# A change to a kernel

A Trainium2 kernel in Tile. Each change is traced through the code before it is run; then its result is given, and at the end why.

## The inputs

From the reference program:

~~~python
D_MODEL = 1024
BATCH = 1
SEQ = 256
DEPTH = 1
GRID_W = 64
CTX_LEN = 256
HEAD_DIM = 64
ATT_HEADS = 8
ATT_KV_HEADS = 2
ATT_GROUPS = ATT_HEADS // ATT_KV_HEADS
ATT_DIM = ATT_HEADS * HEAD_DIM
KV_DIM = ATT_KV_HEADS * HEAD_DIM
WINDOW = 128
BLOCK = 128
ROPE_BASE = 10000.0
ATT_SCALE = HEAD_DIM ** -0.5
NEG_INF = -1e30
RWKV_HEADS = 8
RWKV_DIM = RWKV_HEADS * HEAD_DIM
DECAY_LORA = 64
ICL_LORA = 64
GATE_LORA = 128
GN_EPS = 64e-5
N_EXPERTS = 32
TOP_K = 4
D_EXPERT = D_MODEL
SWIGLU_LIMIT = 7.0
SWIGLU_ALPHA = 1.702
MOE_BLOCK = 128
RMS_EPS = 1e-6
ATT_COLS = ATT_DIM + 2 * KV_DIM
RWKV_SIZES = (RWKV_DIM, RWKV_DIM, RWKV_DIM, DECAY_LORA, DECAY_LORA, ICL_LORA, ICL_LORA, GATE_LORA)
RWKV_COLS = sum(RWKV_SIZES)
RWKV_OFFSETS = tuple(int(o) for o in np.cumsum(RWKV_SIZES)[:-1])
GATE_COLS = 2 * D_MODEL
PROJ_COLS = ATT_COLS + RWKV_COLS + GATE_COLS
F32 = jnp.float32
kernel_name = 'hybrid_gqa_rwkv7_moe_diffusion_layer'
~~~

The reference program's inputs, by name, type and shape:

~~~text
x: float32 [1, 256, 1024]
c: float32 [1, 1024]
ctx: float32 [1, 256, 1024]
c_ctx: float32 [1024]
w_ada: float32 [1, 1024, 6144]
b_ada: float32 [1, 6144]
g_pre_mix: float32 [1, 1024]
g_post_mix: float32 [1, 1024]
g_pre_ffn: float32 [1, 1024]
g_post_ffn: float32 [1, 1024]
w_in: float32 [1, 1024, 4736]
b_in: float32 [1, 4736]
mu_prev: float32 [1, 1920]
mu_next: float32 [1, 1920]
att_sinks: float32 [1, 8]
w0_f: float32 [1, 512]
w0_b: float32 [1, 512]
w2_f: float32 [1, 64, 512]
w2_b: float32 [1, 64, 512]
a0_f: float32 [1, 512]
a0_b: float32 [1, 512]
a2_f: float32 [1, 64, 512]
a2_b: float32 [1, 64, 512]
g2: float32 [1, 128, 512]
k_k: float32 [1, 512]
k_a: float32 [1, 512]
r_k: float32 [1, 8, 64]
ln_x_w: float32 [1, 512]
ln_x_b: float32 [1, 512]
w_up_att: float32 [1, 512, 1024]
w_up_rwkv: float32 [1, 512, 1024]
w_out: float32 [1, 1024, 1024]
w_router: float32 [1, 1024, 32]
b_router: float32 [1, 32]
w_gate_up: float32 [1, 32, 1024, 2048]
b_gate_up: float32 [1, 32, 2048]
w_down: float32 [1, 32, 1024, 1024]
b_down: float32 [1, 32, 1024]
~~~

## The kernel

This version passes the check below. Parts that the changes do not touch are left out, as marked.

~~~python
import math
from contextlib import ExitStack
import concourse.bass as bass
import concourse.tile as tile
from concourse import mybir
from concourse._compat import with_exitstack
F32 = mybir.dt.float32
F32R = mybir.dt.float32r
I32 = mybir.dt.int32
AF = mybir.ActivationFunctionType
ALU = mybir.AluOpType
PSUM = bass.MemoryType.PSUM
AX = mybir.AxisListType
D = 1024
T = 256
NE = 32
HD = 64
ATT_SCALE = HD ** -0.5
GN_EPS = 64e-5
RMS_EPS = 1e-6
LIMIT = 7.0
ALPHA = 1.702
EH = math.exp(-0.5)
SLOT = 64
K0, WL, AL, V0, KA, VA, R0, GL, Q0, G0 = 0, 4, 5, 6, 10, 11, 12, 16, 17, 21
NT_IN = 37
ENG = ("PE", "DVE", "Activation", "Pool")
FILL = dict(k0=2.91, k1=2.86, k=1.75, f0=5.3, f1=5.0, i0=0.7, j=0.5, j1=2.88, c1=2.0, c2=2.04, c3=2.4, d1=1.5, d2=2.58, c4=2.1, g=4.49)
_PC = {}
def _layout():
    o = 0
    for name, n in (("c", 16), ("bada", 16), ("gpre", 8), ("rb", 17), ("mup", 17), ("mun", 17),
                    ("qb", 4), ("kb", 2), ("w0", 8), ("a0", 8), ("kk", 4), ("ka", 4), ("rk", 4),
                    ("lnw", 4), ("lnb", 4), ("gb", 16)):
        _PC[name] = (o, n)
        o += n
    return o
NPC = _layout()
CO = {}
def _clayout():
    o = 0
    for name, n in (("bones", 128), ("cen", 128), ("rot", 128), ("cos", 256), ("sin", 256),
                    ("am0", 128), ("am1", 128), ("sm0", 128), ("sm1", 128), ("scan", 256), ("hb", 128)):
        CO[name] = (o, n)
        o += n
    o = 2048
    for name, n in (("ident", 128), ("one", 2), ("sel", 2), ("tri", 128)):
        CO[name] = (o, n)
        o += n
    return o
NCO = _clayout()
@with_exitstack
def kernel_body(ctx: ExitStack, tc: tile.TileContext, A, out, dbg=None, stop=None):
    nc = tc.nc
    PE, V, S, G = nc.tensor, nc.vector, nc.scalar, nc.gpsimd
    dma = nc.sync.dma_start
    def mm(o, lhsT, rhs, start=True, stop=True):
        PE.matmul(o, lhsT, rhs, start=start, stop=stop)
    def show(name, ap):
        if dbg is not None and name in dbg:
            dma(dbg[name], ap)
    psum = ctx.enter_context(tc.tile_pool(name="psum", bufs=1, space=PSUM))
    heap = ctx.enter_context(tc.tile_pool(name="heap", bufs=1))
    work = ctx.enter_context(tc.tile_pool(name="work", bufs=1))
    keep = ctx.enter_context(tc.tile_pool(name="keep", bufs=1))
    dram = ctx.enter_context(tc.tile_pool(name="dram", bufs=1, space=bass.MemoryType.DRAM))
    banks = {"pm": 4, "pf": 2, "pa": 2}
    works = {"wz": 4, "we": 5}
    def view(t, shape, p0=0):
        n = 1
        for d in shape[1:]:
            n *= d
        v = t[p0:p0 + shape[0], 0:n]
        if len(shape) == 3:
            v = v.rearrange("p (a b) -> p a b", b=shape[2])
        elif len(shape) == 4:
            v = v.rearrange("p (a b c) -> p a b c", b=shape[2], c=shape[3])
        return v
    def bank(tag, shape=(128, 512)):
        return view(psum.tile([128, 512], F32, tag=tag, name=tag, bufs=banks[tag]), shape)
    def U(slot, name, shape=(128, 2048)):
        return view(heap.tile([128, 2048], F32, tag="u" + slot, name=name), shape)
    def W(tag, name, shape):
        return view(work.tile([128, 520], F32, tag=tag, name=name, bufs=works[tag]), shape)
    def small(name, n, bufs=2):
        return work.tile([128, n], F32, tag=name, name=name, bufs=bufs)
    def split_hi(eng, hi, src):
        if eng is S:
            S.activation(hi.bitcast(F32R), src, AF.Copy)
        else:
            eng.tensor_copy(hi.bitcast(F32R), src)
    def split_lo(eng, lo, src, hi):
        eng.tensor_tensor(lo.bitcast(F32R), src, hi, op=ALU.subtract)
    def mm3(o, lhsT, rhs, start=True, stop=True):
        (ah, al_), (bh, bl) = ([t.bitcast(F32R) for t in q] for q in (lhsT, rhs))
        mm(o, ah, bl, start, False)
        mm(o, ah, bh, False, False)
        mm(o, al_, bh, False, stop)
    cst2 = keep.tile([128, 132], F32, name="cst2")
    pc = keep.tile([128, NPC], F32, name="pc")
# ... lines 101 to 116 left out
    def C(name, a=0, b=None):
        o, n = CO[name]
        t = cst
        if o >= 2048:
            t, o = cst2, o - 2048
        return t[:, o + a:o + (n if b is None else b)]
    def P(name, i=0, n=None):
        o, m = _PC[name]
        return pc[:, o + i:o + i + (1 if n is None else n)]
    ident = C("ident")
    silu = keep.tile([128, 8, 2], F32, name="silu")
    cT = keep.tile([128, 8, 32], F32, name="cT")
    G.memset(cT, 0.0)
    cv = P("c", 0, 16).rearrange("p (k r) -> p k r", r=2)
    S.activation(silu, cv, AF.Tanh, scale=0.5)
    V.tensor_scalar(silu, silu, 1.0, 0.5, op0=ALU.add, op1=ALU.mult)
    S.activation(small("ss", 2, 4)[:, 0:1], silu[:, 0, 0:1], AF.Sqrt)
    V.tensor_tensor(cT[:, :, 0:2], silu, cv, op=ALU.mult)
    def rms_scale(src, slot):
        junk = U(slot, "junk", (128, D))
        ss = small("ss", 2, 4)[:, 0:1]
        S.activation(junk, src, AF.Square, accum_out=ss)
        V.tensor_scalar(ss, ss, 1.0 / D, RMS_EPS, op0=ALU.mult, op1=ALU.add)
        S.activation(ss, ss, AF.Sqrt)
        V.reciprocal(ss, ss)
        return ss
    def mean_scale(ss):
        V.tensor_tensor(ss[:, 0:1], ss[:, 0:1], ss[:, 1:2], op=ALU.add)
        V.tensor_scalar(ss[:, 0:1], ss[:, 0:1], 1.0 / D, RMS_EPS, op0=ALU.mult, op1=ALU.add)
        S.activation(ss[:, 0:1], ss[:, 0:1], AF.Sqrt)
        V.reciprocal(ss[:, 0:1], ss[:, 0:1])
    hraw = [U(f"j{r}", "hraw", (128, 8, 256)) for r in range(2)]
    hT = [[U(f"h{2 * r + q}", f"h{r}{q}", (128, 8, 256)) for q in range(2)] for r in range(2)]
    region = ExitStack()
    region.enter_context(tc.manual_schedule(engines={mybir.EngineType.PE}))
    for i in range(4):
        rs = rms_scale(xin[i], "a5")
        V.tensor_scalar(xin[i], xin[i], rs, None, op0=ALU.mult)
    wm = bank("pa", (32, 256))
    for _ in range(14):
        mm(wm, cT[:, 0], cT.rearrange("p k r -> p (k r)"))
    def transposes(ks):
        for k in ks:
            tp = bank("pm", (128, 4, 128))
            for i in range(4):
                PE.transpose(tp[:, i, :], xin[i][:, k * 128:(k + 1) * 128], ident)
            tpv = tp.rearrange("p (r a) b -> p r (a b)", r=2)
            for r in (1, 0):
                if k % 2:
                    S.activation(hraw[r][:, k], tpv[:, r], AF.Copy)
                else:
                    V.tensor_copy(hraw[r][:, k], tpv[:, r])
    mod = keep.tile([128, 2, 8, 2], F32, name="mod")
# ... lines 170 to 181 left out
        ks = slice(2 * q, 2 * q + 2)
# ... lines 183 to 199 left out
    def prep(ti):
        if ti in win or ti >= NT_IN:
            return
        n = len(win)
        raw = raws[min(n // 2, 2)][:, n % 2]
        dma(raw, A["win"][ti])
        slot = ("w0", "w1", "a6", "a2", "q0", "a5", "x1")[n] if n < 7 else ("w0", "w1")[(n - 7) % 2]
        t = U(slot, "win", (128, 2, 1024))
        split_hi(S, t[:, 0], raw)
        split_lo((G, G, V, V, G, V)[n] if n < 6 else (G, V)[n % 2], t[:, 1], raw, t[:, 0])
        win[ti] = [t[:, q].rearrange("p (k c) -> p k c", c=128) for q in range(2)]
    def proj(ti, n, ps, ks):
        prep(ti)
        for k in ks:
            for r in range(n // 256):
                mm3(ps[:, r * 256:r * 256 + 256], [w[:, k] for w in win[ti]], [h[:, k] for h in hT[r]],
                    k == 0 and r == 0, k == 7 and r == n // 256 - 1)
        if 7 in ks:
            for t in range(ti + 1, ti + 4):
                if ti > 5:
                    prep(t)
    streams = []
    debt = [0.0]
    def fill(us):
        debt[0] = max(debt[0], 0.0) + us if debt[0] > 0 else debt[0] + us
        while debt[0] > 0 and streams:
            try:
                debt[0] -= next(streams[0])
            except StopIteration:
                streams.pop(0)
    def proj_g(ti, n, out, tag="pf"):
        ps = bank(tag, (128, n))
        step = 1024 // n
        for k in range(0, 8, step):
            proj(ti, n, ps, range(k, k + step))
            yield 1.35
        out.append(ps)
# ... lines 237 to 256 left out
    dpc = keep.tile([128, 66], F32, name="dpc")
# ... lines 258 to 268 left out
    hgb = keep.tile([128, 16], F32, name="hgb")
    V.tensor_scalar(hgb, P("gb", 0, 16), 0.5, None, op0=ALU.mult)
    sinks = keep.tile([128, 8], F32, name="sinks")
    dma(sinks, A["sinks"].partition_broadcast(128))
    def shifted_g(ti, n, dst):
        o = []
        yield from proj_g(ti, n, o)
        shifted(ti, n, dst, o[0])
    def shifted(ti, n, dst, ps):
        ns = n // 256
        zp = W("wz", "zp", (128, 2, 258))
        G.memset(zp[:, 0:ns, 0:258:257], 0.0)
        u = W("wz", "zu", (128, 512))
        psv = ps.rearrange("p (s t) -> p s t", t=256)
        uv = u[:, 0:n].rearrange("p (s t) -> p s t", t=256)
        S.activation(zp[:, 0:ns, 1:257], psv, AF.Identity, bias=P("rb", ti))
        S.activation(uv, psv, AF.Identity, bias=bc0[:, ti:ti + 1], scale=c0[:, ti:ti + 1])
        V.scalar_tensor_tensor(uv, zp[:, 0:ns, 0:256], P("mup", ti), uv, op0=ALU.mult, op1=ALU.add)
        V.scalar_tensor_tensor(dst.rearrange("p (s t) -> p s t", t=256), zp[:, 0:ns, 2:258], P("mun", ti), uv,
                               op0=ALU.mult, op1=ALU.add)
    dr_mod = dram.tile([4, 1024], F32, name="drmod")
# ... lines 290 to 315 left out
        V.tensor_tensor(mbg[0], ps, mbg[0], op=ALU.add)
# ... lines 317 to 324 left out
    def ada_first():
        for k in range(8):
            yield from ada_tile(0, k, ("b0", "b1", "j0", "j1", "x0", "s1")[k % 6])
    def mix(a, b):
        todo = [a, b]
        while todo:
            for g in list(todo):
                try:
                    yield next(g)
                except StopIteration:
                    todo.remove(g)
    def chain_of(*gs):
        for g in gs:
            yield from g
# ... lines 339 to 369 left out
    LCP = keep.tile([128, 4, 2, 8], F32, name="LCP")
    LCl = keep.tile([64, 2, 8, 8], F32, name="LCl")
# ... lines 372 to 374 left out
    dr_ch = dram.tile([2, 4, 128, 4, 448], F32, name="drch")
    dr_m = [dram.tile([2, 64, 8, 4, 64], F32, name=f"dm{s}") for s in range(2)]
    nfeat = [0]
    late = []
    def chunks(t):
        return t.rearrange("p (c t) -> p c t", t=64)
    def feat(s, j, d):
# ... lines 382 to 400 left out
        E = W("we", "E", (128, 520))
# ... lines 402 to 404 left out
        S.activation(Ei, chunks(cb), AF.Exp, scale=-1.0)
        n = 4 - s
        G.tensor_copy(LCP[:, j, d, 4 * s + 1:4 * s + 1 + n], Ee[:, 0:n, 64] if d == 0 else Ee[:, ::-1, 0][:, 0:n])
        S.activation(kfac, ti, AF.Identity, scale=hka[:, j:j + 1], bias=oka[:, j:j + 1])
# ... lines 409 to 469 left out
    vt = view(qkv[:, 1536:2048], (128, 4, 128))
    def rope(raw, dst):
        ps = bank("pf", (128, 256))
        mm(ps, C("rot"), raw)
        t = W("wz", "rt", (128, 256))
        V.tensor_tensor(t, ps, C("sin"), op=ALU.mult)
        G.tensor_tensor(dst, raw, C("cos"), op=ALU.mult)
        V.tensor_tensor(dst, dst, t, op=ALU.add)
# ... lines 478 to 481 left out
        S.activation(kraw, o[0], AF.Identity, bias=P("kb"))
        yield from proj_g(VA, 512, o)
        vraw = W("wz", "vraw", (128, 512))
        S.activation(vraw, o[1], AF.Identity, bias=P("kb", 1))
# ... lines 486 to 493 left out
    def att_queries():
        raw = []
        for j in range(5):
            if j < 4:
                o = []
                yield from proj_g(Q0 + j, 256, o)
                qraw = W("wz", "qraw", (128, 256))
                S.activation(qraw, o[0], AF.Identity, bias=qb8[:, j:j + 1], scale=ATT_SCALE)
                raw.append(qraw)
            if j > 0:
                rope(raw[j - 1], qT[:, j - 1, :])
                yield 0.4
    def last_state(s):
        a, b = (5 * s, 5 + 3 * s)
        for par in range(2):
            G.tensor_copy(LCl[:, :, par:8:2, a:b].rearrange("p d j c -> p j d c"),
                          LCP[par * 64:par * 64 + 64, :, :, a:b])
    def gate_low():
        yield from shifted_g(GL, 256, gl)
        S.activation(gl, gl, AF.Tanh, scale=0.5)
        V.tensor_scalar(gl, gl, 0.5, 0.5, op0=ALU.mult, op1=ALU.add)
    gates = [[(kf, nkk)[i // 4][:, i % 4, 256 - 256 * b:512 - 256 * b] for i in range(8)] for b in range(2)]
    def gate(b, i):
        o = []
        yield from proj_g(G0 + 8 * b + i, 256, o)
        sg = gates[b][i]
        S.activation(sg, o[0], AF.Tanh, bias=hgb[:, 8 * b + i:8 * b + i + 1], scale=0.5)
        G.tensor_scalar(sg, sg, 0.5, 0.5, op0=ALU.mult, op1=ALU.add)
# ... lines 522 to 535 left out
    def token_values(s, slot):
        cb0 = 4 - 4 * s
        xu = U(slot, f"xu{s}", (128, 8, 4, 64))
        for c2 in range(2):
            ps = bank("pm", (128, 4, 128))
            for j in range(4):
                PE.transpose(ps[:, j, :], vf[:, j, (cb0 + 2 * c2) * 64:(cb0 + 2 * c2 + 2) * 64], ident)
            for e in range(2):
                S.activation(xu[64:128, :, 2 * c2 + e, :],
                             ps[e * 64:e * 64 + 64].rearrange("p j (h v) -> p (j h) v", h=2), AF.Copy)
        return xu
# ... lines 547 to 569 left out
    dr_x = [dram.tile([2, 128, 32, 32], F32, name=f"dx{s}") for s in range(2)]
    def join(s, t1, t2):
# ... lines 572 to 584 left out
        Z = [W("we", "Z", (128, 16, 32)) for _ in range(2)]
# ... lines 586 to 648 left out
        def states(g):
            xn = bank("pm", (128, 4, 64))
            for q in range(4):
                for d in range(2):
                    mm(xn[rows[d], q, :], fac(d, 4 * g + q)[1], xu[:, 4 * g + q, cs[d], :])
            return xn
        def write(g, xn):
            tile_n, cols_n = nxt
            for d in range(2):
                dst = tile_n[0:64, groups[g], cols_n[d], :]
                if ex[d] is not None:
                    V.tensor_tensor(dst, xn[rows[d]], ex[d][:, groups[g]], op=ALU.add)
                elif d == 0:
                    V.tensor_copy(dst, xn[rows[d]])
                else:
                    S.activation(dst, xn[rows[d]], AF.Copy)
        def sums(g):
            for d in range(2):
                for h in range(4 * g, 4 * g + 4):
                    j, par = divmod(h, 2)
                    pr = rows[par]
                    _, _, rside, r = fac(d, h)
                    mm(yp[pr, d, j, :], xs[pr, d, j, :], r, True, False)
                    mm(yp[pr, d, j, :], xu[:, h, cs[d], :], rside, False, True)
# ... lines 673 to 702 left out
    def gate_rwkv():
        for j in range(4):
            ps = bank("pm", (128, 256))
            mm(ps, lora[:, 2, j * 128:(j + 1) * 128], gl)
            S.activation(ggate[:, j], ps, AF.Copy, scale=P("lnw", j))
            V.scalar_tensor_tensor(bonv[:, j], bonv[:, j], P("lnb", j), ps, op0=ALU.add, op1=ALU.mult)
    def parts(t, *ns):
        o = 0
        for n in ns:
            yield t[:, o:o + n]
            o += n
# ... lines 714 to 738 left out
        def turn(pb):
            pt, pT = view(pb[:, 0:1024], (128, 2, 512)), view(pb[:, 1024:2048], (128, 2, 4, 128))
            for g in range(2):
                ps = bank("pa", (128, 4, 128))
                for kc in range(4):
                    PE.transpose(ps[:, kc, :], pt[:, g, kc * 128:(kc + 1) * 128], ident)
                S.activation(pT[:, g], ps, AF.Copy)
        def values(u, pb):
            qt, j = divmod(u, 4)
            pT = view(pb[:, 1024:2048], (128, 2, 4, 128))
            ps = bank("pa", (128, 128))
            for kc in range(4):
                for g in range(2):
                    mm(ps[rows[g]], vt[:, kc, rows[g]], pT[:, g, kc], kc == 0, kc == 3)
            ts = slice(qt * 128, qt * 128 + 128)
            split_hi(S, attT[:, 0, j, ts], ps)
            split_lo(V, attT[:, 1, j, ts], ps, attT[:, 0, j, ts])
# ... lines 756 to 766 left out
    inv1 = inverse(1, U("j0", "Mu"), U("j1", "Xi"))
    join0 = join(0, U("h2", "Tt0"), U("h3", "Nt"))
    next(join0)
    next(inv1)
    for q in late:
        dma(*q)
    xu0 = token_values(0, "x1")
    streams.append(mix(attention(), chain_of(*[gate(1, i) for i in range(8)])))
    fill(FILL["i0"] / 2)
# ... lines 776 to 778 left out
    def fac0(i):
        return lambda d, h: (sc0[d][:, h, (i, 3 - i)[d], :], bkt0[d][:, h, (i, 3 - i)[d], :], None, None)
    for i in range(4):
        nxt = (xu0, (i + 1, 2 - i)) if i < 3 else (xu1, (0, 3))
# ... lines 783 to 785 left out
    def prep_up(slot):
        i = len(wu)
        raw = raws[2][:, i % 2]
        dma(raw, A["wup"][:, i])
        t = U(slot, "wu", (128, 2, 1024))
        split_hi(S, t[:, 0], raw)
        split_lo((G, V)[i % 2], t[:, 1], raw, t[:, 0])
        wu.append((t[:, 0], t[:, 1]))
    mg = U("a1", "merged", (128, 8, 256))
    def up(b, t, src):
        ps = bank("pf", (128, 256))
        for k in range(4):
            mm3(ps, [w[:, t * 128:(t + 1) * 128] for w in wu[4 * b + k]], [src[:, q, k] for q in range(2)],
                k == 0, k == 3)
        if b == 0:
            V.tensor_tensor(gates[0][t], ps, gates[0][t], op=ALU.mult)
        else:
            V.tensor_tensor(mg[:, t], ps, gates[1][t], op=ALU.mult)
            G.tensor_tensor(mg[:, t], mg[:, t], gates[0][t], op=ALU.add)
    def up_att():
        for t in range(8):
            up(0, t, attT)
            yield 1.35
    def prep_ups():
        for slot in ("w0", "w1", "h0", "h1", "s0", "s1", "h2", "a2"):
            prep_up(slot)
        yield 0.0
# ... lines 813 to 815 left out
    def lines(src, k0, w, ps, first, last):
        tp = bank("pa", (128, 4, 128))
        for k in range(4):
            PE.transpose(tp[:, k], src[:, k * 128:(k + 1) * 128], ident)
        t = W("wz", "lT", (128, 4, 128))
        S.activation(t, tp, AF.Copy)
        yield 0.9
        for k in range(4):
            mm(ps, t[:, k], w[:, k0 + k], first and k == 0, last and k == 3)
        yield 0.4
    def logits_x():
        dma(mcol, dr_mod[0:3].rearrange("a (k p) -> p a k", p=128))
        dma(x2t, A["xc"][0:T].rearrange("(i p) d -> p i d", p=128))
        G.tensor_tensor(wrA, wr, mcol[:, 2].unsqueeze(2).to_broadcast([128, 8, NE]), op=ALU.mult)
        G.tensor_tensor(wrG, wrA, mcol[:, 0].unsqueeze(2).to_broadcast([128, 8, NE]), op=ALU.mult)
        for i in range(2):
            ps = bank("pf", (128, NE))
            for h in range(2):
                yield from lines(x2[i][:, h * 512:h * 512 + 512], 4 * h, wrA, ps, h == 0, h == 1)
            V.tensor_copy(Lx[:, i], ps)
        ps = bank("pf", (128, NE))
        for h in range(2):
            sfb = W("wz", "sfb", (128, 4, 128))
            G.tensor_copy(sfb, mcol[:, 1, 4 * h:4 * h + 4].unsqueeze(2).to_broadcast([128, 4, 128]))
            for k in range(4):
                mm(ps, sfb[:, k], wr[:, 4 * h + k], h == 0 and k == 0, h == 1 and k == 3)
            yield 0.4
        V.tensor_tensor(brr, ps, brr, op=ALU.add)
    streams.append(chain_of(prep_ups(), mix(up_att(), logits_x())))
    join1 = join(1, U("j0", "Tt1"), U("h3", "Nt"))
    next(join1)
    Tt1 = next(join1)
    rtr = U("h3", "rtr")
    yT, wr, wrA, wrG, tri, brr, Lx = parts(rtr, 1024, 256, 256, 256, 128, 32, 64)
    yT = yT.rearrange("p (j t) -> p j t", t=256)
    wr, wrA, wrG = (t.rearrange("p (k e) -> p k e", e=NE) for t in (wr, wrA, wrG))
    Lx = Lx.rearrange("p (i e) -> p i e", e=NE)
    dma(wr, A["wr"])
    dma(brr, A["br"].partition_broadcast(128))
    dma(tri, A["cst"][:, CO["tri"][0]:CO["tri"][0] + 128])
    def fac1(ct):
        def f(d, h):
            j, par = divmod(h, 2)
            t = ct[d]
            return (t[:, j, par * 128:par * 128 + 64], t[:, j, 256 + par * 64:320 + par * 64],
                    t[:, j, par * 128 + 64:par * 128 + 128], t[rows[par], j, 384:448])
        return f
    yr = []
    def group_norm(c0, step):
        def part(t):
            return t.rearrange("p j (c t) -> p j c t", t=64)[:, :, c0:c0 + step + 1:step]
        ps = bank("pm")
        for j in range(4):
            mm(view(ps, (128, 4, 128))[:, j], C("cen"), part(yT)[:, j])
        ps = view(ps, (128, 4, 2, 64))
        sq = W("we", "gsq", (128, 4, 128))
        cen = W("we", "cen", (128, 4, 2, 64))
        S.activation(sq.rearrange("p j (c t) -> p j c t", t=64), ps, AF.Square)
        V.tensor_tensor(cen, ps, part(ggate), op=ALU.mult)
        yield 0.9
        ps = bank("pm", (128, 128))
        for j in range(4):
            mm(ps[32 * j:32 * j + 32], C("bones", 0, 128)[:, 0:128:4], sq[:, j])
        var = W("we", "var", (128, 128))
        V.tensor_scalar(var, ps, 1.0 / 64, GN_EPS, op0=ALU.mult, op1=ALU.add)
        S.activation(var, var, AF.Sqrt)
        V.reciprocal(var, var)
        yield 0.9
        for j in range(4):
            ps = bank("pm", (128, 2, 64))
            js = slice(32 * j, 32 * j + 32)
            mm(ps, C("hb")[js], var[js])
            V.tensor_tensor(cen[:, j], cen[:, j], ps, op=ALU.mult)
        V.tensor_tensor(cen, cen, part(bonv), op=ALU.add)
# ... lines 890 to 894 left out
    for i in range(4):
        ct = []
        for d in range(2):
            t = U((("x1", "j1"), ("b0", "b1"))[i % 2][d], "ct", (128, 4, 448))
            dma(t, dr_ch[d, (i, 3 - i)[d]])
            ct.append(t)
# ... lines 901 to 916 left out
    dr_x2 = dram.tile([T, D], F32, name="drx2")
# ... lines 918 to 921 left out
    rt = keep.tile([128, 2, 3, NE], F32, name="rt")
    posm, mask, gate = rt[:, :, 0], rt[:, :, 1], rt[:, :, 2]
    lg = small("lg", 2 * NE, 1).rearrange("p (i e) -> p i e", i=2)
    ss, Lm, mc = {}, {}, {}
    def outp(i, h, *others):
        mx = bank("pm")
        for k in range(8):
            mm(mx, mg[:, k, i * 128:(i + 1) * 128], wo[k // 2][:, k % 2, h * 512:(h + 1) * 512], k == 0, k == 7)
# ... lines 930 to 933 left out
        if h == 0:
            ss[i] = small("ss", 2, 4)
            Lm[i] = bank("pf", (128, NE))
        S.activation(W("wz", "mj", (128, 512)), mx, AF.Square, accum_out=ss[i][:, h:h + 1])
        mc[i, h] = W("we", "mc", (128, 512))
        S.activation(mc[i, h], mx, AF.Copy)
        V.tensor_tensor(m1[i][:, hs], mx, Gm[:, hs], op=ALU.mult)
    def logits(i, h):
        yield
        yield from lines(mc[i, h], 4 * h, wrG, Lm[i], h == 0, h == 1)
    def norms(i):
        s2 = small("ss", 2, 4)
        for h in range(2):
            hs = slice(h * 512, h * 512 + 512)
            V.scalar_tensor_tensor(x2[i][:, hs], m1[i][:, hs], ss[i][:, 0:1], x2[i][:, hs], op0=ALU.mult, op1=ALU.add)
            S.activation(W("wz", "mj", (128, 512)), x2[i][:, hs], AF.Square, accum_out=s2[:, h:h + 1])
            (G, V)[h].tensor_tensor(hf[i][:, hs], x2[i][:, hs], Af[:, hs], op=ALU.mult)
        l = lg[:, i]
        V.scalar_tensor_tensor(l, Lm[i], ss[i][:, 0:1], Lx[:, i], op0=ALU.mult, op1=ALU.add)
        mean_scale(s2)
        return s2
    def finish(i, s2, h):
        hs = slice(h * 512, h * 512 + 512)
        t = hf[i][:, hs]
        if h == 0:
            S.activation(t, t, AF.Copy, scale=s2[:, 0:1])
            G.tensor_tensor(t, t, Sf[:, hs], op=ALU.add)
        else:
            V.scalar_tensor_tensor(t, t, s2[:, 0:1], Sf[:, hs], op0=ALU.mult, op1=ALU.add)
    def top4(i, s2):
        l = lg[:, i]
        V.scalar_tensor_tensor(l, l, s2[:, 0:1], brr, op0=ALU.mult, op1=ALU.add)
        m8 = small("m8", 8)
        V.max(m8, l)
        V.tensor_copy(m4[i][:, 0:4], m8[:, 0:4])
        r = small("rep", NE)
        V.match_replace(r, m4[i], l, -3.0e38)
        V.tensor_tensor(mask[:, i], r, l, op=ALU.not_equal)
        V.tensor_scalar(l, l, m8[:, 0:1], None, op0=ALU.subtract)
    def places(i):
        ps = bank("pm", (128, NE))
        if i == 1:
            mm(ps, ones, mask[:, 0], True, False)
        mm(ps, tri, mask[:, i], i == 0, True)
        V.scalar_tensor_tensor(posm[:, i], ps, 1.0, mask[:, i], op0=ALU.add, op1=ALU.mult)
    wring = ["b0", "b1", "x1", "j1", "j0", "c", "a2", "t0", "h2", "x0", "a3", "a4", "w0", "w1", "h0", "h1", "a1", "q0",
             "h3"]
    nw = [0]
    wtiles = {}
    def load_weights(tiles, slots):
        for (e, t), slot in zip(tiles, slots):
            w = U(slot, "wx", (128, 2, 1024) if t >= 8 else (128, 2048))
            dma(w, A["wgu"][e, t] if t < 8 else A["wdn"][e, t - 8])
            wtiles[e, t] = w
    wseq = [(e - t // 8, t) for e in range(NE + 1) for t in range(12) if (e > 0 or t < 8) and (e < NE or t >= 8)]
    def load_next(n):
        n = min(n, len(wseq) - nw[0])
        load_weights(wseq[nw[0]:nw[0] + n], [wring[i % len(wring)] for i in range(nw[0], nw[0] + n)])
        nw[0] += n
    def select(e, n):
        oh = W("we", "oh", (128, 2, n * SLOT))
        for i in range(2):
            V.tensor_tensor(oh[:, i].rearrange("p (n s) -> p n s", s=SLOT), iota.unsqueeze(1).to_broadcast([128, n, SLOT]),
                            posm[:, i, e:e + n].unsqueeze(2).to_broadcast([128, n, SLOT]), op=ALU.is_equal)
        return oh
    region.close()
    region.enter_context(tc.manual_schedule(engines={getattr(mybir.EngineType, n) for n in ENG}))
    m4 = [small("m4", 8) for _ in range(2)]
    for i in range(2):
        G.memset(m4[i], -3.0e38)
    iota = keep.tile([128, SLOT], F32, name="iota")
    G.iota(iota, pattern=[[1, SLOT]], base=1, channel_multiplier=0, allow_small_or_imprecise_dtypes=True)
    ones = W("we", "ones", (128, 128))
    G.memset(ones, 1.0)
    outp(0, 0)
    outp(0, 1, logits(0, 0))
    outp(1, 0, logits(0, 1))
    mean_scale(ss[0])
    s2 = norms(0)
    top4(0, s2)
# ... lines 1014 to 1018 left out
    next(g)
    mean_scale(ss[1])
    for _ in g:
        pass
# ... lines 1023 to 1029 left out
    dma(dr_x2.rearrange("(i p) d -> p i d", p=128), x2t)
    show("hf", hft)
    region.close()
    gs = small("gs", 2, 1)
    S.activation(lg, lg, AF.Exp)
    V.tensor_tensor(lg, lg, mask, op=ALU.mult)
    V.tensor_reduce(gs, lg, AX.X, ALU.add)
    V.reciprocal(gs, gs)
    V.tensor_tensor(gate, lg, gs.unsqueeze(2).to_broadcast([128, 2, NE]), op=ALU.mult)
    ps = bank("pm", (32, NE))
    for i in range(2):
        mm(ps[0:1], ones[:, 0:1], mask[:, i], i == 0, i == 1)
    nbs = W("wz", "nb", (1, 128))
    nb, nc1 = nbs[:, 0:NE + 1], nbs[:, 64:64 + NE]
    cnt = keep.tile([1, NE + 1], I32, name="cnt")
    V.tensor_copy(nc1, ps[0:1])
    V.memset(nb, 0.0)
    V.tensor_scalar(nb[:, 0:NE], nc1, float(SLOT), None, op0=ALU.is_gt)
    for b in (2, 3):
        V.scalar_tensor_tensor(nb[:, 0:NE], nc1, float(b * SLOT), nb[:, 0:NE], op0=ALU.is_gt, op1=ALU.add)
    V.tensor_copy(cnt[:, 0:1], nb[:, 0:1])
    V.scalar_tensor_tensor(cnt[:, 1:NE + 1], nb[:, 0:NE], 4.0, nb[:, 1:NE + 1], op0=ALU.mult, op1=ALU.add)
    show("rt", rt)
    if stop == "router":
        return
    load_next(len(wring) - 12)
    bgu = W("we", "bgu", (128, 2, NE, 8))
    dma(bgu, A["bgu"])
    scr = U("s0", "scr", (128, 4, 512))
    y = U("a5", "y", (128, 2, D))
    G.memset(y, 0.0)
    def add_biases():
        bdn = [W("we", "bdn", (32, 512)) for _ in range(2)]
        for h in range(2):
            nc.scalar.dma_start(bdn[h], A["bdn"][:, h * 512:(h + 1) * 512])
        for i in range(2):
            ps = bank("pf", (32, 128))
            PE.transpose(ps, gate[:, i], ident)
            gT = W("wz", "gT", (32, 128))
            V.tensor_copy(gT, ps)
            for h in range(2):
                ps = bank("pa")
                mm(ps, gT, bdn[h])
                V.tensor_tensor(y[:, i, h * 512:(h + 1) * 512], ps, y[:, i, h * 512:(h + 1) * 512], op=ALU.add)
    def gather(oh, dst):
        w = oh.shape[2]
        per = 512 // w
        for k0 in range(0, 8, per):
            n = min(per, 8 - k0)
            ps = bank("pa", (128, n, w))
            for k in range(n):
                for i in range(2):
                    mm(ps[:, k, :], hf[i][:, (k0 + k) * 128:(k0 + k + 1) * 128], oh[:, i], i == 0, i == 1)
            S.activation(dst[:, k0:k0 + n], ps, AF.Copy)
    def ffn_up(e, xT, dst):
        gu = [bank("pm"), bank("pm")]
        for k in range(8):
            for m in range(2):
                for h in range(2):
                    c = m * 1024 + h * 512
                    mm(gu[m][h * 64:h * 64 + 64], xT[:, k], wtiles[e, k][:, c:c + 512], k == 0, k == 7)
        gus = [W("wz", f"gus{m}", (128, 512)) for m in range(2)]
        S.activation(gus[0], gu[0], AF.Copy)
        V.tensor_copy(gus[1], gu[1])
        f = []
        for m in range(2):
            ps = bank("pf", (128, 4, 128))
            for b in range(4):
                PE.transpose(ps[:, b, :], gus[m][:, b * 128:(b + 1) * 128], ident)
            t = W("wz", f"f{m}", (128, 8, 64))
            V.tensor_tensor(t, ps.rearrange("p b (h s) -> p (b h) s", h=2),
                            bgu[:, m, e].unsqueeze(2).to_broadcast([128, 8, 64]), op=ALU.add)
            f.append(t)
        g, u = f
        V.tensor_scalar(g, g, LIMIT, None, op0=ALU.min)
        V.tensor_scalar(u, u, LIMIT, -LIMIT, op0=ALU.min, op1=ALU.max)
        sg = W("wz", "sgm", (128, 8, 64))
        S.activation(sg, g, AF.Tanh, scale=0.5 * ALPHA)
        V.scalar_tensor_tensor(sg, sg, 1.0, g, op0=ALU.add, op1=ALU.mult)
        V.scalar_tensor_tensor(dst.rearrange("p (k s) -> p k s", s=64), u, 1.0, sg, op0=ALU.add, op1=ALU.mult)
    def ffn_down(e, hT, yt, par, both=False):
        hT = hT.rearrange("p (b h s) -> p b h s", h=2, s=64)
        dn = bank("pa")
        for k in range(8):
            hh, b = divmod(k, 4)
            for n in range(2):
                ro = (n ^ par) * 64
                mm(dn[ro:ro + 64], hT[:, b, hh], wtiles[e, 8 + k // 2][:, k % 2, n * 512:(n + 1) * 512], k == 0, k == 7)
        pr = slice(par * 64, par * 64 + 64)
        for n in range(2):
            ro = (n ^ par) * 64
            if n == 1 and both:
                V.tensor_scalar(yt[n][pr], dn[ro:ro + 64], 0.5, None, op0=ALU.mult)
            else:
                S.activation(yt[n][pr], dn[ro:ro + 64], AF.Copy, scale=0.5)
    def token_gates(og, rows):
        ps = bank("pf", (128, 2, 128))
        for i in range(2):
            PE.transpose(ps[0:rows, i], og[:, i], ident)
        gt = W("wz", "gt", (128, 2, 128))
        S.activation(gt[0:rows], ps[0:rows], AF.Copy)
        return gt[0:rows]
    def pair_gates(e):
        og = W("we", "og", (128, 2, 2 * SLOT))
        for i in range(2):
            for n in range(2):
                V.tensor_scalar(og[:, i, n * SLOT:(n + 1) * SLOT], iota, posm[:, i, e + n:e + n + 1],
                                gate[:, i, e + n:e + n + 1], op0=ALU.is_equal, op1=ALU.mult)
        return token_gates(og, 128)
    def combine(gt, yt):
        for i in range(2):
            for n in range(2):
                ps = bank("pa")
                mm(ps, gt[:, i], yt[n])
                V.tensor_tensor(y[:, i, n * 512:(n + 1) * 512], ps, y[:, i, n * 512:(n + 1) * 512], op=ALU.add)
    dr_h = dram.tile([2, 128, 512], F32, name="drh")
    spo = cT.rearrange("p k r -> p (k r)").rearrange("p (q i s) -> p q i s", q=2, s=SLOT)
    def block_places(e, b):
        pb = small("pb", 2, 1)
        V.tensor_scalar(pb, posm[:, :, e], -float(b * SLOT), None, op0=ALU.add)
        return pb
    def spill_up(e, b=1):
        with tc.If((cvs[e] & 3) >= b):
            if b < 3:
                spill_up(e, b + 1)
            pb = block_places(e, b)
            for i in range(2):
                V.tensor_scalar(spo[:, 0, i], iota, pb[:, i:i + 1], None, op0=ALU.is_equal)
            x1 = W("wz", "x1", (128, 8, 64))
            gather(spo[:, 0], x1)
            ffn_up(e, x1, scr[:, 2])
            if b > 1:
                G.dma_start(dr_h[b - 2], scr[:, 2])
    def spill_down(e, b=1):
        with tc.If(cvs[e + 1] >= 4 * b):
            if b > 1:
                G.dma_start(scr[:, 2], dr_h[b - 2])
            pb = block_places(e, b)
            for i in range(2):
                V.tensor_scalar(spo[:, 1, i], iota, pb[:, i:i + 1], gate[:, i, e:e + 1], op0=ALU.is_equal, op1=ALU.mult)
            y1 = [W("wz", f"y1{n}", (128, 512)) for n in range(2)]
            ffn_down(e, scr[:, 2], y1, 0)
            combine(token_gates(spo[:, 1], 64), [t[0:64] for t in y1])
            if b < 3:
                spill_down(e, b + 1)
    def spill(e):
        with tc.If(cvs[e] > 0, label=f"spill{e}"):
            if e > 0:
                spill_down(e - 1)
            if e < NE:
                spill_up(e)
    def hint(e):
        tc.mark_branch_hint_location(f"spill{e}", "LikelyTaken")
    cvs = [v for a, b in ((0, NE), (NE, NE + 1))
           for v in nc.values_load_multi_w_load_instructions(cnt[0:1, a:b], min_val=0, max_val=15)[1]]
    xT = U("s1", "xT", (128, 8, 256))
    hint(0)
    for e in range(NE):
        r = e % 4
        if e == 0 or e == 2:
            gather(oh[:, :, e * 64:e * 64 + 128], xT[:, :, e * 64:e * 64 + 128])
        spill(e)
        ffn_up(e, xT[:, :, r * 64:r * 64 + 64], scr[:, e % 2])
        load_next(8)
        hint(e + 1)
        if e > 0:
            if e % 2 == 1:
                yt = [W("we", "yt", (128, 512)) for _ in range(2)]
            ffn_down(e - 1, scr[:, (e - 1) % 2], yt, (e - 1) % 2)
            if e % 2 == 0:
                combine(pair_gates(e - 2), yt)
            load_next(4)
        if e == 4:
            add_biases()
        if r == 3 and e < NE - 1:
            oh = select(e + 1, 4)
            gather(oh, xT)
    x2t = U("j0", "x2b", (128, 2, D))
    dma(x2t, dr_x2.rearrange("(i p) d -> p i d", p=128))
    Gf = U("c", "Gf", (128, D))
    dma(Gf, dr_mod[3:4].partition_broadcast(128))
    spill(NE)
    gt = pair_gates(NE - 2)
    region.enter_context(tc.manual_schedule(engines={getattr(mybir.EngineType, n) for n in ENG}))
    S.activation(small("ss", 2, 4)[:, 0:1], gt[:, 0, 0:1], AF.Sqrt)
    yp = [[bank("pm") for n in range(2)] for i in range(2)]
    for i in range(2):
        for n in range(2):
            mm(yp[i][n], ident, y[:, i, n * 512:(n + 1) * 512], True, False)
    ffn_down(NE - 1, scr[:, 1], yt, 1, True)
    ss = [small("ss", 2, 4) for i in range(2)]
    for i in range(2):
        for n in range(2):
            hs = slice(n * 512, n * 512 + 512)
            mm(yp[i][n], gt[:, i], yt[n], False, True)
            S.activation(W("wz", "mj", (128, 512)), yp[i][n], AF.Square, accum_out=ss[i][:, n:n + 1])
            V.tensor_tensor(y[:, i, hs], yp[i][n], Gf[:, hs], op=ALU.mult)
        mean_scale(ss[i])
        for n in range(2):
            hs = slice(n * 512, n * 512 + 512)
            V.scalar_tensor_tensor(y[:, i, hs], y[:, i, hs], ss[i][:, 0:1], x2t[:, i, hs], op0=ALU.mult, op1=ALU.add)
            dma(out[i * 128:(i + 1) * 128, hs], y[:, i, hs])
    region.close()
def pack(inputs):
    import numpy as np
    f = np.float32
    g = {k: np.asarray(v) for k, v in inputs.items()}
    def cols(v):
        return np.asarray(v).reshape(-1, 128).T
    o = {}
    o["xc"] = np.concatenate([g["x"][0], g["ctx"][0]], 0)
    qperm = np.concatenate([np.arange(h * 64, h * 64 + 64) for j in range(4) for h in (j, j + 4)])
    rw = 768
    order = [rw + 512 + 128 * j + np.arange(128) for j in range(4)]
    order += [rw + 1536 + np.arange(128), rw + 1664 + np.arange(128)]
    order += [rw + 1024 + 128 * j + np.arange(128) for j in range(4)]
    order += [512 + np.arange(128), 640 + np.arange(128)]
    order += [rw + 128 * j + np.arange(128) for j in range(4)]
# ... lines 1248 to 1251 left out
    w_in, b_in = g["w_in"][0], g["b_in"][0]
    o["win"] = w_in[:, order].reshape(8, 128, NT_IN, 128).transpose(2, 1, 0, 3).reshape(NT_IN, 128, 1024)
    bt = b_in[order].reshape(NT_IN, 128).T
    rwt = order[:17 * 128] - rw
    shift = [np.where(rwt < 0, f(0), g[n][0][np.maximum(rwt, 0)]) for n in ("mu_prev", "mu_next")]
    parts = {
        "c": np.stack([cols(g["c"][0]), cols(g["c_ctx"])], -1).reshape(128, 16),
        "bada": cols(g["b_ada"][0][:2048]),
        "gpre": cols(g["g_pre_mix"][0]),
# ... lines 1261 to 1263 left out
        "a0": np.concatenate([cols(g["a0_f"][0]), cols(g["a0_b"][0])], 1),
        "kk": cols(g["k_k"][0]), "ka": cols(g["k_a"][0]), "rk": cols(g["r_k"][0].reshape(-1)),
        "lnw": cols(g["ln_x_w"][0]), "lnb": cols(g["ln_x_b"][0]),
        "gb": bt[:, G0:G0 + 16],
# ... lines 1268 to 1272 left out
    wa = g["w_ada"][0]
    o["wada1"] = wa[:, :2048].reshape(2, 4, 128, 2, 4, 256).transpose(4, 0, 2, 1, 3, 5).reshape(8, 128, 2048)
    o["wada2"] = wa[:, 2048:].reshape(8, 128, 2, 2048).transpose(2, 0, 1, 3)
    o["lora"] = np.stack([np.concatenate([g["w2_f"][0], g["w2_b"][0]], 0),
                          np.concatenate([g["a2_f"][0], g["a2_b"][0]], 0), g["g2"][0]], 1)
    cst = np.zeros((128, NCO), f)
    def put(name, v):
        a, n = CO[name]
        cst[:, a:a + n] = v
# ... lines 1282 to 1314 left out
    mr = np.zeros((2, 2, 128, 512), f)
    bb = g["b_ada"][0][2048:].reshape(2, 4, 512)
    gg = np.stack([g["g_post_mix"][0], np.ones(1024, f), g["g_pre_ffn"][0], g["g_post_ffn"][0]]).reshape(2, 4, 512)
    for j in range(4):
        mr[:, 0, 32 * j] = bb[:, j]
        mr[:, 1, 32 * j] = gg[:, j]
    o["mrow"] = mr
    o["sinks"] = g["att_sinks"][0][[0, 1, 2, 3, 4, 5, 6, 7]].reshape(1, 8)
    wua = g["w_up_att"][0][qperm].reshape(4, 128, 1024)
    wur = g["w_up_rwkv"][0].reshape(4, 128, 1024)
    o["wup"] = np.concatenate([wua, wur], 0).transpose(1, 0, 2)
    o["wout"] = g["w_out"][0].reshape(8, 128, 1024).transpose(1, 0, 2)
    o["wr"] = g["w_router"][0].reshape(8, 128, 32).transpose(1, 0, 2)
    o["br"] = g["b_router"][0].reshape(1, 32)
    wgu = g["w_gate_up"][0].reshape(32, 8, 128, 1024, 2)
    o["wgu"] = np.ascontiguousarray(wgu.transpose(0, 1, 2, 4, 3)).reshape(32, 8, 128, 2048)
    o["wdn"] = np.ascontiguousarray(g["w_down"][0].reshape(32, 4, 2, 128, 1024).transpose(0, 1, 3, 2, 4))
    bgu = g["b_gate_up"][0].reshape(32, 2, 4, 128, 2)
    o["bgu"] = bgu.transpose(3, 4, 0, 2, 1).reshape(128, 2, 32, 8)
    o["bdn"] = g["b_down"][0]
    return {k: np.ascontiguousarray(v, dtype=f) for k, v in o.items()}
def kernel(**inputs):
    import concourse.bacc as bacc
    from concourse.bass_utils import run_bass_kernel_spmd
    nc = bacc.Bacc("TRN2", target_bir_lowering=False, num_devices=1)
    arrays, args = {}, {}
    for name, a in pack(inputs).items():
        arrays[f"in_{name}_dram"] = a
        args[name] = nc.dram_tensor(f"in_{name}_dram", a.shape, mybir.dt.from_np(a.dtype), kind="ExternalInput").ap()
    out = nc.dram_tensor("out_0_dram", (T, D), F32, kind="ExternalOutput").ap()
    with tile.TileContext(nc) as tc:
        kernel_body(tc, args, out)
    r = run_bass_kernel_spmd(nc, [arrays], core_ids=[0])
    return r.results[0]["out_0_dram"].reshape(1, T, D)
~~~

## The check

Each version is built for the chip and then run in the instruction-level simulator with its race detector on. The run must end, and the outputs must be finite and agree with the reference within bounds. A version can fail by a data race, a semaphore race, a deadlock, NaN or inf, wrong values, a read of memory that it has not written, or a refusal by the build. The simulator fills memory that was never written with NaN and refuses most reads of bytes that still belong to an earlier tile. Tile gives a tile its slot at its first write; tiles of one tag take their slots in the order in which the code first writes them, while other ready work may be reordered; a deadlock over slots is found when the kernel is built. The race detector takes semaphore waits and drains, with what follows from them, as order. Queue order serves between TensorE's matmuls and transposes, except in the row-tile case below; on another engine it does not order a compute instruction's write after an earlier compute instruction's read, whatever the distance. It also counts as data races, when nothing orders them, two engines on one PSUM bank and 32-partition quadrant, reads included; two matmuls from different row tiles of one tiling mode into one bank and quadrant; and two Pool instructions in which different Q7 cores both read or both write the same 16 partitions, the cores being counted from each operand's start partition. A wait on an engine's compute instruction covers its earlier compute instructions. Most reads of SBUF or PSUM bytes last written under another tensor's name are refused, padding included.

## Change 1, to the kernel above

~~~diff
--- before.py
+++ after.py
@@ -1042,6 +1042,7 @@
     nbs = W("wz", "nb", (1, 128))
     nb, nc1 = nbs[:, 0:NE + 1], nbs[:, 64:64 + NE]
     cnt = keep.tile([1, NE + 1], I32, name="cnt")
+    arm = W("we", "arm", (1, NE + 1)).bitcast(I32)
     V.tensor_copy(nc1, ps[0:1])
     V.memset(nb, 0.0)
     V.tensor_scalar(nb[:, 0:NE], nc1, float(SLOT), None, op0=ALU.is_gt)
@@ -1049,6 +1050,7 @@
         V.scalar_tensor_tensor(nb[:, 0:NE], nc1, float(b * SLOT), nb[:, 0:NE], op0=ALU.is_gt, op1=ALU.add)
     V.tensor_copy(cnt[:, 0:1], nb[:, 0:1])
     V.scalar_tensor_tensor(cnt[:, 1:NE + 1], nb[:, 0:NE], 4.0, nb[:, 1:NE + 1], op0=ALU.mult, op1=ALU.add)
+    V.tensor_scalar(arm, cnt, 0, None, op0=ALU.is_gt)
     show("rt", rt)
     if stop == "router":
         return
@@ -1081,13 +1083,13 @@
                 for i in range(2):
                     mm(ps[:, k, :], hf[i][:, (k0 + k) * 128:(k0 + k + 1) * 128], oh[:, i], i == 0, i == 1)
             S.activation(dst[:, k0:k0 + n], ps, AF.Copy)
-    def ffn_up(e, xT, dst):
-        gu = [bank("pm"), bank("pm")]
-        for k in range(8):
+    def ffn_gu(e, xT, gu, ks=range(8)):
+        for k in ks:
             for m in range(2):
                 for h in range(2):
                     c = m * 1024 + h * 512
                     mm(gu[m][h * 64:h * 64 + 64], xT[:, k], wtiles[e, k][:, c:c + 512], k == 0, k == 7)
+    def ffn_act(e, gu, dst):
         gus = [W("wz", f"gus{m}", (128, 512)) for m in range(2)]
         S.activation(gus[0], gu[0], AF.Copy)
         V.tensor_copy(gus[1], gu[1])
@@ -1148,20 +1150,20 @@
         pb = small("pb", 2, 1)
         V.tensor_scalar(pb, posm[:, :, e], -float(b * SLOT), None, op0=ALU.add)
         return pb
-    def spill_up(e, b=1):
-        with tc.If((cvs[e] & 3) >= b):
-            if b < 3:
-                spill_up(e, b + 1)
+    def spill_up(e, n, b):
+        with tc.If((n & 3) >= b):
             pb = block_places(e, b)
             for i in range(2):
                 V.tensor_scalar(spo[:, 0, i], iota, pb[:, i:i + 1], None, op0=ALU.is_equal)
             x1 = W("wz", "x1", (128, 8, 64))
             gather(spo[:, 0], x1)
-            ffn_up(e, x1, scr[:, 2])
+            gu = [bank("pm"), bank("pm")]
+            ffn_gu(e, x1, gu)
+            ffn_act(e, gu, scr[:, 2])
             if b > 1:
                 G.dma_start(dr_h[b - 2], scr[:, 2])
-    def spill_down(e, b=1):
-        with tc.If(cvs[e + 1] >= 4 * b):
+    def spill_down(e, n, b):
+        with tc.If(n >= 4 * b):
             if b > 1:
                 G.dma_start(scr[:, 2], dr_h[b - 2])
             pb = block_places(e, b)
@@ -1170,28 +1172,37 @@
             y1 = [W("wz", f"y1{n}", (128, 512)) for n in range(2)]
             ffn_down(e, scr[:, 2], y1, 0)
             combine(token_gates(spo[:, 1], 64), [t[0:64] for t in y1])
-            if b < 3:
-                spill_down(e, b + 1)
-    def spill(e):
-        with tc.If(cvs[e] > 0, label=f"spill{e}"):
-            if e > 0:
-                spill_down(e - 1)
-            if e < NE:
-                spill_up(e)
-    def hint(e):
-        tc.mark_branch_hint_location(f"spill{e}", "LikelyTaken")
-    cvs = [v for a, b in ((0, NE), (NE, NE + 1))
-           for v in nc.values_load_multi_w_load_instructions(cnt[0:1, a:b], min_val=0, max_val=15)[1]]
+    engs = [getattr(mybir.EngineType, n) for n in ENG]
+    arms = [v for a, b in ((0, NE), (NE, NE + 1)) for v in
+            nc.values_load_multi_w_load_instructions(arm[0:1, a:b], engs, min_val=0, max_val=1)[1]]
+    def index(e):
+        return {g: arms[e] for g in engs}
+    def arm_hint(e):
+        tc.switch_hint(index(e), 2, f"spill{e}")
+    def in_arms(e, rest):
+        for way in tc.Switch(index(e), 2, f"spill{e}"):
+            if way == 1:
+                n = nc.values_load_multi_w_load_instructions(cnt[0:1, e:e + 1], engs, min_val=0, max_val=15)[1][0]
+                for b in (1, 2, 3):
+                    if e > 0:
+                        spill_down(e - 1, n, b)
+                for b in (3, 2, 1):
+                    if e < NE:
+                        spill_up(e, n, b)
+            rest()
     xT = U("s1", "xT", (128, 8, 256))
-    hint(0)
+    arm_hint(0)
     for e in range(NE):
         r = e % 4
         if e == 0 or e == 2:
             gather(oh[:, :, e * 64:e * 64 + 128], xT[:, :, e * 64:e * 64 + 128])
-        spill(e)
-        ffn_up(e, xT[:, :, r * 64:r * 64 + 64], scr[:, e % 2])
+        gu = [bank("pm"), bank("pm")]
+        xe = xT[:, :, r * 64:r * 64 + 64]
+        ffn_gu(e, xe, gu, range(1))
+        in_arms(e, lambda: ffn_gu(e, xe, gu, range(1, 8)))
+        arm_hint(e + 1)
+        ffn_act(e, gu, scr[:, e % 2])
         load_next(8)
-        hint(e + 1)
         if e > 0:
             if e % 2 == 1:
                 yt = [W("we", "yt", (128, 512)) for _ in range(2)]
@@ -1208,15 +1219,14 @@
     dma(x2t, dr_x2.rearrange("(i p) d -> p i d", p=128))
     Gf = U("c", "Gf", (128, D))
     dma(Gf, dr_mod[3:4].partition_broadcast(128))
-    spill(NE)
     gt = pair_gates(NE - 2)
+    S.activation(small("ss", 2, 4)[:, 0:1], gt[:, 0, 0:1], AF.Sqrt)
+    in_arms(NE, lambda: ffn_down(NE - 1, scr[:, 1], yt, 1, True))
     region.enter_context(tc.manual_schedule(engines={getattr(mybir.EngineType, n) for n in ENG}))
-    S.activation(small("ss", 2, 4)[:, 0:1], gt[:, 0, 0:1], AF.Sqrt)
     yp = [[bank("pm") for n in range(2)] for i in range(2)]
     for i in range(2):
         for n in range(2):
             mm(yp[i][n], ident, y[:, i, n * 512:(n + 1) * 512], True, False)
-    ffn_down(NE - 1, scr[:, 1], yt, 1, True)
     ss = [small("ss", 2, 4) for i in range(2)]
     for i in range(2):
         for n in range(2):
~~~

### Trace

1. The diff, hunk by hunk.
- Hunk 1 adds `arm`, a (1, 33) view of a new `we` tile (5 bufs), bitcast to I32.
- Hunk 2 writes `arm` as `cnt > 0` on VectorE.
- Hunk 3 splits `ffn_up` into `ffn_gu` (matmuls into caller-supplied `gu`, over `ks`) and `ffn_act`.
- Hunks 4 and 5 make `spill_up` and `spill_down` non-recursive, with a count `n`; `spill_up` allocates its own two `pm` banks.
- Hunk 5 replaces the `tc.If` with `tc.Switch` on `arms[e]`, loaded on PE, DVE, Activation and Pool. In the loop, `gu` and the k = 0 matmuls come before the Switch, k = 1..7 run inside it through `rest()`, and `ffn_act` follows it.
- Hunk 6 moves the last spill after `pair_gates(NE - 2)` and the last `ffn_down` into the Switch, ahead of the `yp` seeding.

2. Is `arm` written before it is read? `V.tensor_scalar(arm, cnt, 0, None, op0=ALU.is_gt)` covers partition 0, columns 0..32. It follows the two writes that fill `cnt[:, 0:1]` and `cnt[:, 1:NE + 1]`. The loads read `arm[0:1, 0:32]` and `arm[0:1, 32:33]`, the same 33 words. Values of `cnt` are at most 4·3+3 = 15, exact in the fp32 ALU, and the result is 0 or 1 as `max_val=1` states. The read is covered by the write.

3. Does `arm` exhaust the five `we` slots? At its write, `ones` has had its last printed read in the count matmul, and `oh` for experts 0..3 (allocated in left-out lines) is live. `arm` is released once the `arms` loads finish, before the loop. From then on the peak is `bgu`, two `yt`, `oh` and `og`, which is 5, or `bgu` and two `bdn` at e = 4 after `combine` frees `yt`. Since `arm` is gone by then, the peak stays within 5.

4. The `pm` count on the spill path, with 4 bufs. The outer `gu` takes slots 1 and 2 at its k = 0 writes and holds them until `ffn_act` after the Switch. Inside way 1, `spill_up(e, n, 3)` takes slots 3 and 4 and frees them at `S.activation(gus[0], gu[0], AF.Copy)` and `V.tensor_copy(gus[1], gu[1])`. Then b = 2 and b = 1 reuse 3 and 4 in turn. The peak is exactly 4, and each inner pair is released by instructions that precede the next pair's first write. No inner request waits on the outer `gu`.

5. Does the open accumulation group survive the Switch? At k = 0, `mm(gu[m][h * 64:h * 64 + 64], ..., k == 0, k == 7)` starts with `first_mm`: h = 0 on quadrants 0–1, h = 1 on quadrants 2–3. The Trainium skill, page "PSUM — Partial Sum Buffer", states that such a matmul clears the written-bits only over its own bank and the quadrants it writes. The spill matmuls go to the two other `pm` banks, to `pa` (`gather`, `ffn_down`, `combine`) and to `pf` (transposes). Two live tiles never share a bank, so the bits of the outer `gu` stay set, and k = 1..7 add onto k = 0 in both ways.

6. The order of the flattened spills, run by hand. The old recursion ran `spill_up` deepest first: 3, 2, 1. The new `for b in (3, 2, 1)` matches. With `n & 3` = 3, b = 3 stores to `dr_h[1]`, b = 2 to `dr_h[0]`, and b = 1 leaves its result in `scr[:, 2]`. On the next trip `n` = 12 + nb[e+1]. Down b = 1 uses `scr[:, 2]`, b = 2 reloads `dr_h[0]`, b = 3 reloads `dr_h[1]`. The test `n >= 4 * b` with `n = 4·nb[e-1] + nb[e]` and nb[e] ≤ 3 equals nb[e-1] ≥ b. At e = 0, `cnt[0] = nb[0]` and only ups run. At e = 32, `nb[32] = 0` from the memset and only downs run. Every `dr_h` read has its store one trip earlier under the same condition.

7. Which engines does way 1 need? Spill code uses V, S, PE and `G.dma_start`, all in `ENG`. No `dma` on the sync queue sits inside the Switch: `load_next` and the `x2t`, `Gf` loads are outside. The inner `n` is loaded on the same four engines as the index.

8. Weight ring of 19 slots. `wseq` runs (0,0..7), then (1,0..7), (0,8..11), (2,0..7), (1,8..11), and so on. On trip e ≥ 1 the Switch reads (e,0..7) and (e-1,8..11), 12 tiles at indices 12e-4 .. 12e+7. For e = 5 these are 56..67, a span of 12 within 19 slots. Tile 67 needs the slot of tile 48, which is (4,4), last read in trip 4's Switch. Trip order of `load_next` is unchanged and `load_next(8)` still follows all up-projection reads, so `wtiles[e-1, 8..11]` exists when the Switch is traced. At e = 32 the tiles (31,8..11) are read inside the Switch only.

9. The tail. `gt` from `token_gates` is a `wz` tile (4 bufs) and is now live across the last Switch. Inside, `spill_down(31, n, b)` holds `y1` (2 tiles) and its own `gt` (1 tile). Total 1 + 2 + 1 = 4. All three inner tiles are released by `combine` before the next b. The spill-ups are skipped by `e < NE`, so `x1`, `gus`, `f`, `sg` never meet the outer `gt`. The count fits with nothing spare.

10. `yt` at the tail. It was allocated at e = 31, where `ffn_down(30, ..., 0)` wrote partitions 0..63. `ffn_down(NE - 1, scr[:, 1], yt, 1, True)` now writes partitions 64..127 in both ways through `rest()`. `scr[:, 1]` comes from `ffn_act(31, ...)`. The reader `mm(yp[i][n], gt[:, i], yt[n], False, True)` comes after the Switch, so all 128 partitions are written on either path. With `both`, ScalarE reads `dn[64:128]` and VectorE reads `dn[0:64]`, different quadrants.

11. The `y` seed. `mm(yp[i][n], ident, y[...], True, False)` must see the last spill's additions. It stands after `in_arms(NE, ...)`, and the Switch contains those `combine` writes, so Tile tracks the read after them. The four `yp` banks need all of `pm`; the last `gu` is released by `ffn_act(31)`, and the last Switch allocates no `pm`. The moved `Sqrt` reads `gt[:, 0, 0:1]`, written by `pair_gates`, a gate value that is zero or positive.

12. `xe` and `oh`. For e = 2, `gather` fills `xT` columns 128..255 before `ffn_gu` reads 128..191. For e = 7 the new `gather(oh, xT)` follows all reads of columns 192..255 in trip 7's Switch. The lambda is called inside the same trip, so `e`, `xe`, `gu` bind correctly. The allocation of the first `oh` is left out.

13. Weighing. No printed line shows a fault. Slot counts reach but do not exceed their limits (`pm` 4 of 4, `wz` 4 of 4, `we` 5 of 5), and the spill order equals the old one. How `tc.Switch` and `switch_hint` schedule slots and semaphores the Trainium skill does not say, which leaves a residual chance of a build refusal or slot deadlock. The riskiest new access is the k = 1..7 accumulation onto `gu` after spill matmuls; it is closed by `gu = [bank("pm"), bank("pm")]` inside `spill_up`, which puts those matmuls in other banks. The forecast is a pass.

Verdict before the run: it passes the check (chance of passing: 66 in 100).

### Result

The version deadlocked.

~~~text
DeadlockException: Deadlock detected!
Tile y10_23781 (needed by I-23743, BassTileSwitchBlock from kernel.py::1183) is waiting for a slot of tag 'wz' of pool 'work' (bufs=4); only 1 of that tag's slots is held (by gt_23739), but this control-flow block can't start until as many are free as its body uses.
If the tiles on a line above must be live at the same time, raise bufs= for their tag or give some of them another tag.
  line 1355, in kernel: with tile.TileContext(nc) as tc:
~~~

## Why change 1 failed

Another version passed the same check. Against the failing version (the hunks that bear on the fault; 9 others are left out):

~~~diff
--- before.py
+++ after.py
@@ -1219,10 +1219,9 @@
     dma(x2t, dr_x2.rearrange("(i p) d -> p i d", p=128))
     Gf = U("c", "Gf", (128, D))
     dma(Gf, dr_mod[3:4].partition_broadcast(128))
+    in_arms(NE, lambda: ffn_down(NE - 1, scr[:, 1], yt, 1, True))
     gt = pair_gates(NE - 2)
     S.activation(small("ss", 2, 4)[:, 0:1], gt[:, 0, 0:1], AF.Sqrt)
-    in_arms(NE, lambda: ffn_down(NE - 1, scr[:, 1], yt, 1, True))
-    region.enter_context(tc.manual_schedule(engines={getattr(mybir.EngineType, n) for n in ENG}))
     yp = [[bank("pm") for n in range(2)] for i in range(2)]
     for i in range(2):
         for n in range(2):
~~~

The build finds a slot deadlock at the last Switch. `gt = pair_gates(NE - 2)` takes one of the four `wz` slots through `token_gates`, and only `mm(yp[i][n], gt[:, i], yt[n], False, True)` frees it. The change put `in_arms(NE, ...)` between the two.

The deciding rule comes from the message: a control-flow block cannot start until as many slots are free as its body uses. The body holds three `spill_down` calls of three `wz` tiles each (`y10`, `y11`, an inner `gt`), nine in all. With `gt_23739` held, three slots are free, and the message implies the body takes all four. The block waits for `gt`'s slot, and `gt` waits for a matmul behind the block.

In the original kernel `spill(NE)` stood before `gt = pair_gates(NE - 2)`, which protected these lines. The passing version restores that order by moving `in_arms(NE, ...)` above it. Tiles of one tag are first written in code order, so `gt` now follows the body's tiles. This removes the cycle and is a cure. The hunk also drops the `region.enter_context` line, but that line stands after the block, and the matmul that frees `gt` reads `yt`, which the block writes, so it could not run first in any case.

At most four tiles need be live at once, so the objection is the builder's slot rule; the Trainium skill does not cover it.

On a chip. The build stops while the instructions are being ordered, so no program exists and nothing reaches a chip.

The trace in hindsight. Step 9 reached the place and closed it wrongly: "Total 1 + 2 + 1 = 4 ... The count fits with nothing spare." The sum is the right peak of live tiles, but it assumes that slots are handed out and returned tile by tile inside the Switch, around a slot held from outside. The block can't start until as many slots are free as its body uses. The diff showed the warning: `spill(NE)` left its place above `gt = pair_gates(NE - 2)`, the body allocates nine `wz` tiles against `"wz": 4`, and the only printed releasing reader of `gt` lies after the block.

Step 13's "No printed line shows a fault" is therefore false, and it ranked the accumulation onto `gu` as riskiest. Step 4 used the same peak count for `pm`. The message names only `wz`, and the printed hunk does not touch the `pm` lines; 9 hunks are left out, so the page does not show whether the passing version keeps them. If it does, the likely reason is that the body itself writes the outer `gu`, whereas it never touches the outer `gt` (not run in isolation). The numbers in steps 8 and 10 recount correctly. Step 3 overcounts what must be live, though its bound holds: in the written order the last `gather` of an `oh` comes before the next `og` is written, so `oh` and `og` need not be live together and the `we` peak of the loop in that order is 4, not 5; "`we` 5 of 5" in step 13 repeats this.

To carry over. When a change moves a `tc.Switch` or `tc.If` between a tile's first write and its last read, list every tile of that tag allocated in the block's body. If the body allocates as many as the tag has bufs and does not use the outer tile, and the outer tile's last read could not run before the block, expect a slot deadlock at the block's entry even where the peak of live tiles fits.
